# A change to a kernel

A Trainium2 kernel in Tile. Each change is traced through the code before it is run; then its result is given, and at the end why.

## The inputs

From the reference program:

~~~python
D_MODEL = 1024
BATCH = 1
SEQ = 512
DEPTH = 1
BLOCK = 128
EPS = 1e-6
MLA_HEADS = 8
MLA_NOPE = 64
MLA_ROPE = 32
MLA_V = 64
MLA_KV_RANK = 256
ROPE_THETA = 10000.0
DIL_PATTERNS = ((128, 1), (512, 4), (2048, 16))
N_DIL_GROUPS = 3
DIL_HEADS = 8
DIL_HEAD_DIM = 64
N_EXPERT_GROUPS = 4
EXPERTS_PER_GROUP = 8
N_EXPERTS = N_EXPERT_GROUPS * EXPERTS_PER_GROUP
TOP_K_EXPERT = 2
D_FF_EXPERT = 256
MLA_Q_COLS = MLA_HEADS * (MLA_NOPE + MLA_ROPE)
DIL_COLS = 3 * N_DIL_GROUPS * DIL_HEADS * DIL_HEAD_DIM
GATE_COLS = 2 * D_MODEL
IN_COLS = MLA_Q_COLS + MLA_KV_RANK + MLA_ROPE + DIL_COLS + GATE_COLS
DEPTH_2 = 2
HEAD_DIM = 64
MOBA_HEADS = 8
SB_HEADS = 8
MOBA_WIDTH = MOBA_HEADS * HEAD_DIM
SB_WIDTH = SB_HEADS * HEAD_DIM
ATTN_IN = 3 * (MOBA_WIDTH + SB_WIDTH)
ATTN_OUT = MOBA_WIDTH + SB_WIDTH
MOBA_BLOCK = 256
MOBA_TOPK = 3
MOBA_Q_CHUNK = 32
SB_Q_BLOCK = 128
ROPE_THETA_2 = 500000.0
ROPE_DIMS = HEAD_DIM // 4
GDN_HEADS = 8
GDN_HEAD_DIM = 128
GDN_CONV = 4
def setup_inputs(seed=0):
    out = dict(first_inputs(seed))
    for name, value in second_inputs(seed + 1).items():
        if name != "x":
            out[name + "_2"] = value
    return out
def setup_inputs(seed=0):
    import zlib
    import numpy as np
    out = dict(_drawn_inputs(seed))
    spreads = {}
    factors = {'norm_attn': 4.388,
     'b_gate': 8.0,
     'norm_ckv': 5.895,
     'q_norm_mla': 8.0,
     'k_norm_mla': 8.0,
     'q_norm_dil': 8.0,
     'k_norm_dil': 5.146,
     'b_router_group': 59.16,
     'b_router_expert': 21.522,
     'norm_mix_g_2': 3.19,
     'norm_ffn_g_2': 13.592,
     'gdn_norm_g_2': 26.694,
     'norm_ffn': 5.57}
    for name, (base, spread) in spreads.items():
        noise = np.random.default_rng([zlib.crc32(name.encode()), seed]).standard_normal(out[name].shape)
        drawn = base * np.exp(spread * noise) if base else spread * noise
        out[name] = jnp.asarray(drawn.astype(out[name].dtype))
    for name, factor in factors.items():
        out[name] = (out[name] * factor).astype(out[name].dtype)
    return out
~~~

## The kernel

This version passes the check below. Parts that the changes do not touch are left out, as marked.

~~~python
import math
from contextlib import ExitStack
from itertools import zip_longest
import numpy as np
import concourse.bass as bass
import concourse.tile as tile
from concourse import mybir
F32 = mybir.dt.float32
F32R = mybir.dt.float32r
BF = mybir.dt.bfloat16
I32 = mybir.dt.int32
AF = mybir.ActivationFunctionType
OP = mybir.AluOpType
# ... lines 14 to 18 left out
NT = 4
D = 1024
KD = 8
def shape_constants():
# ... lines 23 to 46 left out
    at = {}
# ... lines 48 to 55 left out
class Model:
    def __init__(self, tc, I, out):
        self.tc, self.nc, self.I, self.out = tc, tc.nc, I, out
        self.slots = 64
# ... lines 60 to 71 left out
    def ps(self, tag, name=None, bufs=None, dt=F32, shape=(128, 512)):
        return self.psum.tile(list(shape), dt, name=name or tag, tag=tag,
                              bufs=bufs or {"acc": 3, "s": 2, "t": 2, "o": 1}[tag])
# ... lines 75 to 80 left out
        raw = cut(self.wraw.tile([128, 1024], F32, name="wraw"))
# ... lines 82 to 107 left out
    def proj_tok(self, w, c0, ncols, nk, lhs, consume, tail=3, keep=0):
# ... lines 109 to 117 left out
            accs = {t: self.ps("acc" if t < 3 else "s", name=f"acc{t}") for t in range(NT)}
# ... lines 119 to 125 left out
                accs[t] = self.ps("acc", name="acc")
# ... lines 127 to 146 left out
    def rsqrt_mean(self, pool, ss, n, width, name):
        nc = self.nc
        ms = pool.tile([128, width], F32, name=name + "m")
        rs = pool.tile([128, width], F32, name=name + "r")
# ... lines 151 to 153 left out
    def norm_tile(self, pool, h, src, grow):
# ... lines 155 to 157 left out
        rs = self.rsqrt_mean(pool, ss, D, 1, "nt_")
        nc.vector.scalar_tensor_tensor(h, src, rs[:, :1], grow, op0=OP.mult, op1=OP.mult)
        return rs
    def norm_T(self, pool, t, src, A, B, dst, bufs=2):
# ... lines 162 to 167 left out
        rs = self.rsqrt_mean(self.small, ss, D, 1, "nt_")
# ... lines 169 to 214 left out
        nc.scalar.activation(c, r, AF.Sin, scale=-1.0, bias=self.halfpi[:, :1])
        return s, c
    def run(self, at):
        tc, nc, I = self.tc, self.nc, self.I
        self.at = at
        with ExitStack() as ctx:
            E = self.E = ctx.enter_context
            cp = self.cp = E(tc.tile_pool(name="const", bufs=1))
            self.wraw = E(tc.tile_pool(name="wraw", bufs=3))
            self.whl = E(tc.tile_pool(name="whl", bufs=4))
            self.small = E(tc.tile_pool(name="small", bufs=2))
# ... lines 226 to 229 left out
            self.hp = self.hctx.enter_context(tc.tile_pool(name="hT", bufs=1))
# ... lines 231 to 244 left out
            self.one = cp.tile([128, 1], F32, name="one")
# ... lines 246 to 306 left out
    def first_mix(self):
        tc, nc, I = self.tc, self.nc, self.I
# ... lines 309 to 312 left out
        right = dict(side="right", reuse_waits="tile")
        lhs = lambda k, t: (hh[:, k, t * 128:(t + 1) * 128], hl[:, k, t * 128:(t + 1) * 128])
        rhs = lambda k: (hh[:, k], hl[:, k])
        with ExitStack() as ctx:
            E = ctx.enter_context
            kp = E(tc.tile_pool(name="keep", bufs=1, **right))
            oA = (kp.tile([128, 4, T], F32R, name="oAh"), kp.tile([128, 4, T], F32R, name="oAl"))
            with tc.tile_pool(name="nrm", bufs=2, **right) as np_:
# ... lines 321 to 329 left out
            dp = left.enter_context(tc.tile_pool(name="dil", bufs=2, reuse_waits="tile"))
            dil = Dilated(self, ap, dp, w_in, H)
            with tc.tile_pool(name="soft", bufs=1, reuse_waits="tile") as sp:
# ... lines 333 to 336 left out
            with tc.tile_pool(name="dilq", bufs=1, **right) as qp:
# ... lines 338 to 356 left out
                    ps = self.ps("acc", name="gps")
# ... lines 358 to 365 left out
            with tc.tile_pool(name="dilr", bufs=1, **right) as rp:
                dil.combine(rp, oB)
            X = self.new_x()
# ... lines 369 to 371 left out
            mp = E(tc.tile_pool(name="merge", bufs=2, **right))
            M = self.new_h()
# ... lines 374 to 391 left out
        r = self.wraw.tile([128, 1024], F32, name="wraw")[:n, :128]
# ... lines 393 to 402 left out
        nc, I = self.nc, self.I
        m = self.wraw.tile([128, 1024], F32, name="wraw")[:, :I["masks"].shape[1]]
# ... lines 405 to 424 left out
        nc, I = self.nc, self.I
# ... lines 426 to 428 left out
            raw = self.wraw.tile([128, 1024], F32, name="wraw")
# ... lines 430 to 440 left out
                nc.tensor.matmul(p[32 * g:32 * g + 32, :256], self.cst("ones")[:, :32],
                                 self.acc_ada[:, g * 256:(g + 1) * 256], start=True, stop=True)
# ... lines 443 to 466 left out
    def ada_norm(self, pool, l, part, t, bufs=2):
# ... lines 468 to 471 left out
    def add_out(self, pool, w, nk, lhs, gate, after):
        nc, X = self.nc, self.X
        for c in range(2):
            sl = slice(c * 512, c * 512 + 512)
            def consume(t, ps):
# ... lines 477 to 482 left out
    def second_mix(self):
        tc, nc, I, X = self.tc, self.nc, self.I, self.X
        right = dict(side="right", reuse_waits="tile")
        w_in = I["attn_w_in_2"][0]
        with tc.tile_pool(name="nrm2", bufs=2, **right) as np_:
# ... lines 488 to 492 left out
        with ExitStack() as ctx:
            E = ctx.enter_context
# ... lines 495 to 503 left out
            mp = mctx.enter_context(tc.tile_pool(name="moba", bufs=1, **right))
            wp = mctx.enter_context(tc.tile_pool(name="mobaw", bufs=2, **right))
# ... lines 506 to 521 left out
            def roped(a, evict):
                def consume(t, ps):
# ... lines 524 to 548 left out
            def v_proj(a):
                V = self.new_v(ap)
                def consume(t, ps):
# ... lines 552 to 554 left out
            V = v_proj(2)
# ... lines 556 to 569 left out
                    ps = self.ps("acc", name="sps")
# ... lines 571 to 582 left out
            V = v_proj(5)
# ... lines 584 to 609 left out
            tp = E(tc.tile_pool(name="attn", bufs=2, reuse_waits="tile"))
# ... lines 611 to 617 left out
    def stick_pair(self, ap, sp, q, k, V, p, oB):
        nc = self.nc
        banks = [[(0, 0)], [(1, 0)], [(0, 1), (0, 3)], [(1, 1), (1, 3)], [(0, 2), (1, 2)]]
        Z, at = [], {}
        for b, jobs in enumerate(banks):
            z = self.ps(("acc", "s", "acc", "s", "acc")[b], name="Z")
# ... lines 624 to 658 left out
        for b, jobs in enumerate(banks):
            for s, j in jobs:
                _, o, n = at[s, j]
# ... lines 662 to 676 left out
    def ffn(self, l, after):
        tc, nc, I = self.tc, self.nc, self.I
        right = dict(side="right", reuse_waits="tile")
# ... lines 680 to 683 left out
        with tc.tile_pool(name="hid", bufs=1, **right) as hp, tc.tile_pool(name="hidw", bufs=2, **right) as wp:
# ... lines 685 to 687 left out
            for f in range(NF):
# ... lines 689 to 695 left out
                for j in range(2):
# ... lines 697 to 702 left out
                    self.proj_feat(u, KD, rhs, p)
                    ps.append(p)
                s = wp.tile([128, T], F32, name="ao")
# ... lines 706 to 709 left out
            self.add_out(wp, I["ffn_w_out_2"][l], NF,
# ... lines 711 to 713 left out
    def gdn(self):
        tc, nc, I = self.tc, self.nc, self.I
        right = dict(side="right", reuse_waits="tile")
# ... lines 717 to 719 left out
        NH, C = 8, 128
        xd = self.dram.tile([128, NT, D], F32, name="xd")
        nc.sync.dma_start(xd, self.X)
        self.xctx.close()
        rowd = self.dram.tile([2, NH, T], F32, name="rowd")
        with ExitStack() as ctx:
            E = ctx.enter_context
            mp = E(tc.tile_pool(name="gmain", bufs=1, **right))
            tile_ = lambda nm: mp.tile([128, NH, T], F32, name=nm)
            K, Q, V, X = (tile_(n) for n in ("gk", "gq", "gv", "gx"))
            sp = E(tc.tile_pool(name="gsmall", bufs=1, **right))
            lp = E(tc.tile_pool(name="glev", bufs=1, **right))
# ... lines 732 to 746 left out
            raw = self.wraw.tile([128, 1024], F32, name="wraw")[:, :128].rearrange("p (k n) -> p k n", k=KD)
            nc.sync.dma_start(raw, w_in[:, 4096:4112].rearrange("(k p) n -> p k n", p=128))
            uh = self.whl.tile([128, 1024], F32R, name="whi")[:, :128].rearrange("p (k n) -> p k n", k=KD)
            ul = self.whl.tile([128, 1024], F32R, name="wlo")[:, :128].rearrange("p (k n) -> p k n", k=KD)
# ... lines 751 to 753 left out
            for h in range(3):
                u = self.unit(w_in[:, (8 + h) * 128:(9 + h) * 128].rearrange("(k p) n -> p k n", p=128), KD, 128)
                first.append((u, self.ps("acc", name="gps")))
            self.feat_start(first + [((uh, ul), gab[:16])], KD, rhs)
# ... lines 758 to 764 left out
            def decay():
# ... lines 766 to 771 left out
                nc.vector.tensor_tensor(xs[:, :, :8], pv[:, :, :8], dtb[:, None, :].to_broadcast([128, NT, 8]), op=OP.add)
                nc.vector.tensor_scalar(xs[:, :, 8:], pv[:, :, 8:], -1.0, None, op0=OP.mult)
                nc.scalar.activation(sf, xs, AF.Abs)
                nc.scalar.activation(sf, sf, AF.Exp, scale=-1.0)
                nc.scalar.activation(sf, sf, AF.Ln, bias=self.one[:, :1])
                nc.vector.scalar_tensor_tensor(sf, xs, 0.0, sf, op0=OP.max, op1=OP.add)
                nc.scalar.activation(beta, lbeta, AF.Exp, scale=-1.0)
                g = small("gg")
                nc.vector.scalar_tensor_tensor(g, sf[:, :, :8], -1.0, ea[:, None, :].to_broadcast([128, NT, 8]),
# ... lines 781 to 783 left out
                nc.tensor.matmul(ps[:, 32:64], self.cst("ones"), flat(g), start=True, stop=True)
# ... lines 785 to 795 left out
            def proj(f, consume):
                if f in first:
                    return consume(first[f])
                u = self.unit(w_in[:, f * 128:(f + 1) * 128].rearrange("(k p) n -> p k n", p=128), KD, 128)
                ps = self.ps("acc", name="gps")
                self.proj_feat(u, KD, rhs, ps)
                consume(ps)
            def conved(f, dst):
                def consume(ps):
                    y = cw.tile([128, T], F32, name="gy")
                    w = lambda i: conv[:, i * 24 + f:i * 24 + f + 1]
                    nc.scalar.activation(y, ps, AF.Copy, scale=w(3))
# ... lines 808 to 811 left out
                proj(f, consume)
            def with_norms(f0, dst, extra, between=None):
                SS = self.ps("o", name="gss")
                sqs = []
                for h in range(NH):
# ... lines 817 to 819 left out
                    sqs.append(sq)
# ... lines 821 to 841 left out
            def expo(e, col):
                self.masked = nc.gpsimd.tensor_tensor(e, e, mask[:, None, :].to_broadcast([128, 4, C]), op=OP.add)
# ... lines 844 to 883 left out
            def substitute(count):
                for j in steps[:count]:
                    n = 32 - j
                    tv = V[:, 4, j % 2 * 256:][:, :j * n].rearrange("p (i m) -> p i m", i=j)
                    nc.vector.tensor_tensor(tv, U[:, :j, j:j + 1].to_broadcast([128, j, n]),
                                            W[:, j:j + 1, j:].to_broadcast([128, j, n]), op=OP.mult)
                    nc.vector.tensor_tensor(W[:, :j, j:], W[:, :j, j:], tv, op=OP.subtract)
                del steps[:count]
            Xv = X.rearrange("p h (n c) -> p h n c", n=NT)
            with tc.issue_after(self.masked.ins):
                nc.gpsimd.memset(X, 0.0)
# ... lines 895 to 904 left out
            def between(h):
# ... lines 906 to 908 left out
                elif h < 6:
# ... lines 910 to 924 left out
            def merge(h):
# ... lines 926 to 933 left out
                nc.scalar.activation(u, v4(p), AF.Copy)
# ... lines 935 to 947 left out
                nc.scalar.activation(u[hi, :, lo], p[hi, :, lo], AF.Copy)
# ... lines 949 to 953 left out
            def merges(*heads):
                for _ in zip_longest(*(merge(h) for h in heads)):
# ... lines 956 to 958 left out
            for i, h in enumerate(order):
# ... lines 960 to 964 left out
                nc.scalar.activation(V[:, h], p, AF.Copy)
# ... lines 966 to 972 left out
            Z = BT
            def gate(h):
                def consume(ps):
# ... lines 976 to 978 left out
                proj(24 + h, consume)
            rp = E(tc.tile_pool(name="grec", bufs=2, **right))
            S = E(tc.tile_pool(name="gS", bufs=1, **right)).tile([128, NH, C], F32, name="gS")
            h4 = lambda p: p.rearrange("p (h c) -> p h c", h=4)
            def chunk(n, h0):
                ch = slice(n * C, (n + 1) * C)
                hs = range(h0, h0 + 4)
                e = rp.tile([128, 4, C], F32, name="gea2")
                nc.gpsimd.dma_start(e, drow(1, h0, n * C, [[T, 4], [1, C]]))
                expo(e, lambda i: col[:, n, h0 + i:h0 + i + 1])
                KQ = self.ps("acc", name="gKQ")
                for i, h in enumerate(hs):
                    nc.tensor.matmul(h4(KQ)[:, i], K[:, h, ch], Q[:, h, ch], start=True, stop=True)
                at = rp.tile([128, 4, C], F32, name="gat")
                nc.vector.tensor_tensor(at, h4(KQ), e, op=OP.mult)
                if n:
                    KS = self.ps("s", name="gKS")
                    r = rp.tile([128, 4, C], F32, name="gr")
# ... lines 997 to 1004 left out
                vn = rp.tile([128, 4, C], F32, name="gvn")
                nc.vector.tensor_tensor(vn, h4(VN), beta[:, n, h0:h0 + 4, None].to_broadcast([128, 4, C]), op=OP.mult)
                if n < NT - 1:
# ... lines 1008 to 1010 left out
                    kt = rp.tile([128, 4, C], F32, name="gkt")
                    nc.vector.tensor_tensor(kt, h4(p), kd[:, n, h0:h0 + 4, None].to_broadcast([128, 4, C]), op=OP.mult)
# ... lines 1013 to 1017 left out
                if n:
                    for i, h in enumerate(hs):
                        nc.scalar.activation(o[:, i], h4(QS)[:, i], AF.Copy, scale=eq[:, n, h:h + 1])
                if n < NT - 1:
                    SU = self.ps("acc", name="gSU")
# ... lines 1023 to 1030 left out
                AV = self.ps("acc", name="gAV")
                for i, h in enumerate(hs):
                    nc.tensor.matmul(h4(AV)[:, i], at[:, i], vn[:, i], start=True, stop=True)
                if n:
                    nc.vector.tensor_tensor(o, o, h4(AV), op=OP.add)
                else:
                    nc.scalar.activation(o, h4(AV), AF.Copy)
            def level(n, h0):
                o = Vv[:, h0:h0 + 4, n]
                sq = rp.tile([128, 4, C], F32, name="gr")
                nc.scalar.activation(sq, o, AF.Square)
                ss = rp.tile([128, 4], F32, name="goss")
                nc.vector.tensor_reduce(ss, sq, axis=AX.X, op=OP.add)
                rs = self.rsqrt_mean(rp, ss, C, 4, "go")
                nc.gpsimd.tensor_tensor(o, o, rs[:, :, None].to_broadcast([128, 4, C]), op=OP.mult)
# ... lines 1046 to 1080 left out
            M = self.new_h()
# ... lines 1082 to 1091 left out
        X = self.new_x(side="right")
        hctx = ExitStack()
        self.hp = hctx.enter_context(tc.tile_pool(name="hT2", bufs=1, **right))
        for t in range(NT):
            nc.sync.dma_start(X[:, t], xd[:, t])
        with tc.tile_pool(name="gout", bufs=1, **right) as op_:
            row = self.mod_row(op_, 1, 2, "gate")
            self.add_out(op_, I["gdn_w_out_2"][0], KD,
# ... lines 1100 to 1103 left out
    def new_x(self, **where):
        self.xctx = ExitStack()
        self.X = self.xctx.enter_context(
            self.tc.tile_pool(name="X", bufs=1, reuse_waits="tile", **where)).tile([128, NT, D], F32, name="X")
        return self.X
    def finish(self, pool, t):
        nc, I = self.nc, self.I
        if t == 0:
            self.fin = [x.bitcast(F32).rearrange("p k n -> p (k n)") for x in self.new_h()]
            self.fg = self.bcast_row(self.adap, I["final_norm_g_2"], D, "adaacc")
        h = self.fin[t // 2][:, t % 2 * D:(t % 2 + 1) * D]
        halves = [slice(c * 512, c * 512 + 512) for c in range(2)]
        ss = [self.small.tile([128, 1], F32, name="nt_s") for c in range(2)]
        for c, sl in enumerate(halves):
            nc.scalar.activation(h[:, sl], self.X[:, t, sl], AF.Square, accum_out=ss[c])
        s = self.small.tile([128, 1], F32, name="nss")
        nc.gpsimd.tensor_tensor(s, ss[0], ss[1], op=OP.add)
        rs = self.rsqrt_mean(self.small, s, D, 1, "nt_")
        for sl in halves:
            nc.vector.scalar_tensor_tensor(h[:, sl], self.X[:, t, sl], rs[:, :1], self.fg[:, sl], op0=OP.mult, op1=OP.mult)
            nc.sync.dma_start(self.out[0, t * 128:(t + 1) * 128, sl], h[:, sl])
    def moe(self):
        tc, nc, I, X = self.tc, self.nc, self.I, self.X
        right = dict(side="right", reuse_waits="tile")
        SL = self.slots
        NP, NR = 16, 8
        NS = 13
        self.ada_rate = 0
        M = self.M
        h2d = self.dram.tile([T, D], F32, name="h2d")
        with ExitStack() as ctx:
            E = ctx.enter_context
# ... lines 1136 to 1141 stand in the diff
            fetched = {}
            slots = {8: [rawp.tile([128, 2, 1024], F32, name="eraw") for z in range(NR)],
# ... lines 1144 to 1150 stand in the diff
            queue += [(t, 0, "y") for t in range(NT)]
            size = lambda u: 8 if u[0] in "gy" else 4
            def load(raw, e, u, n):
                part = lambda nm: e(nm).rearrange("(p k) n -> p (k n)", p=128)[:, u:u + n]
                if len(raw.shape) > 2:
                    for j, nm in enumerate(("w_gate", "w_up")):
                        nc.sync.dma_start(raw[:, j], part(nm))
                    return raw.rearrange("p j (k n) -> p k j n", n=256)
                nc.sync.dma_start(raw, part("w_down"))
                return raw.rearrange("p (c n) -> p c n", c=2)
            def gather(x, at):
                nc.gpsimd.indirect_dma_start(
                    out=x, out_offset=None, in_=h2d, in_offset=bass.IndirectOffsetOnAxis(ap=at, axis=0),
                    bounds_check=T - 1, oob_is_err=False)
                return x
            def fetch():
                for job in list(queue):
                    q, i, u = job
                    free = slots[size(u)]
                    if u == "y":
                        free = [r for r in free if not any(r is x for x in kept)]
                    if not free or u == "x" and not routed or u == "y" and len(sent) < NS:
                        continue
                    queue.remove(job)
                    raw = free[0]
                    slots[size(u)] = [r for r in slots[size(u)] if r is not raw]
                    if u == "y":
                        for j in range(2):
                            r = (j * NT + q) * 128
                            nc.sync.dma_start(raw[:, j], self.yd[r:r + 128, :])
                        got = raw
                    elif u == "x":
                        got = gather(raw, gidx[:, q:q + 1])
                    else:
# ... lines 1185 to 1190 stand in the diff
                    return [fetched[q, i, f"d{u - 4}"][1] for i in range(2)]
# ... lines 1192 to 1198 stand in the diff
                fetch()
            grow = self.bcast_row(one, I["norm_ffn"][0], D, "mgrow")
            wr = one.tile([128, KD, 36], F32, name="wr")
            nc.gpsimd.dma_start(wr[:, :, :4], I["w_router_group"][0].rearrange("(k p) n -> p k n", p=128))
            nc.gpsimd.dma_start(wr[:, :, 4:], I["w_router_expert"][0].rearrange("(k p) n -> p k n", p=128))
            gc = self.col(one, I["norm_ffn"][0], 128, KD, "gc")
            nc.vector.tensor_tensor(wr, wr, gc[:, :, None].to_broadcast([128, KD, 36]), op=OP.mult)
            br = one.tile([128, 36], F32, name="br")
            for dst, a in ((br[:, :4], I["b_router_group"][0]), (br[:, 4:], I["b_router_expert"][0])):
                nc.gpsimd.dma_start(dst, bass.AP(tensor=a.tensor, offset=a.offset, ap=[[0, 128], [1, a.shape[0]]]))
            iota, tok = self.cst("iota"), self.cst("tok")
            lg = one.tile([128, NT, 4 + 4 + 32], F32, name="lg")
            nc.vector.memset(lg[:, :, :4], -3e38)
            gm = one.tile([128, NT, 8], F32, name="gm")
            ex = one.tile([128, NT, 8], F32, name="ex")
            oh = kp.tile([128, NT, 2, 32], F32, name="ohe")
            both = one.tile([128, NT, 32], F32, name="both")
# ... lines 1216 to 1221 stand in the diff
                if SL < 64:
                    nc.vector.memset(at, 0.0)
                if w:
                    rw = pool.tile([128, 1], F32, name="rw", bufs=3)
                    nc.vector.tensor_scalar(rw, r, float(-w * SL), None, op0=OP.add)
                    r = rw
                nc.vector.tensor_scalar(at[:, :SL], iota[:, :SL], r, val, op0=OP.is_equal, op1=OP.mult)
                return at
            def gather_rows(pool, w, t, ps, val):
                for j in range(2):
                    at = slot_row(pool, w, t, j, val(j))
# ... lines 1233 to 1238 stand in the diff
                nc.gpsimd.dma_start(h2d[t * 128:(t + 1) * 128, :], h)
                def rest():
                    hT = rp.tile([128, KD, 128], F32, name="h2T")
                    for half in range(2):
                        p = self.ps("t", name="h2p")
                        for k in range(4):
                            c = (half * 4 + k) * 128
                            nc.tensor.transpose(p[:, k * 128:(k + 1) * 128], X[:, t, c:c + 128], self.ident)
                        pv = p.rearrange("p (k n) -> p k n", k=4)
                        if half:
                            nc.scalar.activation(hT[:, 4:], pv, AF.Copy)
# ... lines 1250 to 1252 left out
                    for k in range(KD):
                        nc.tensor.matmul(ps[:, :36], hT[:, k], wr[:, k], start=k == 0, stop=k == KD - 1)
                    pr = rps[:, 32 * t:32 * t + 32]
                    if t:
                        nc.tensor.matmul(pr, self.cst("ones"), pre[:, t - 1], start=True, stop=False)
                    tile_ = lambda n, shape, dt=F32: rp.tile([128] + shape, dt, name=n)
                    nc.vector.scalar_tensor_tensor(lg[:, t, 4:], ps[:, :36], rs[:, :1], br, op0=OP.mult, op1=OP.add)
# ... lines 1260 to 1265 left out
                    nc.vector.tensor_scalar(out, iota[:, 4:8], gif[:, :1], -3e38, op0=OP.not_equal, op1=OP.mult)
                    em = tile_("em", [4, 8])
                    nc.vector.tensor_tensor(em, lg[:, t, 8:].rearrange("p (g i) -> p g i", g=4),
                                            out[:, :, None].to_broadcast([128, 4, 8]), op=OP.add)
# ... lines 1270 to 1272 left out
                    nc.vector.max_index(ei, ex[:, t], em)
                    eif = tile_("eif", [2])
                    nc.vector.tensor_copy(eif, ei[:, :2])
                    nc.vector.tensor_tensor(oh[:, t], iota[:, None, :32].to_broadcast([128, 2, 32]),
                                            eif[:, :, None].to_broadcast([128, 2, 32]), op=OP.is_equal)
                    nc.vector.tensor_tensor(both[:, t], oh[:, t, 0], oh[:, t, 1], op=OP.add)
                    if t:
                        nc.vector.tensor_tensor(pre[:, t], pre[:, t - 1], both[:, t], op=OP.add)
# ... lines 1281 to 1286 stand in the diff
                    gather_rows(rp, 0, t, tps[:, :16], lambda j: tok[:, t + NT * j:t + NT * j + 1])
                return rest
            for c in range(2):
                sl = slice(c * 512, c * 512 + 512)
                def consume(t, ps):
                    nc.vector.tensor_tensor(X[:, t, sl], X[:, t, sl], ps, op=OP.add)
                    if c and t == 0:
# ... lines 1294 to 1300 stand in the diff
            slots[4] += [self.whl.tile([128, 1024], F32, name=n) for i in range(4) for n in ("whi", "wlo")]
            fetch()
            self.flush()
            def tokens(ps, gidx, gf, to=None):
                nc.vector.tensor_scalar(gf, ps, 0.0, 1e6, op0=OP.is_equal, op1=OP.mult)
                nc.vector.scalar_tensor_tensor(gf, ps, -1.0, gf, op0=OP.add, op1=OP.add)
                if to is not None:
                    nc.vector.tensor_copy(to, gf)
                    second = one.tile([128, 16], F32, name="second")
# ... lines 1310 to 1318 left out
            nc.tensor.matmul(total, self.cst("ones"), pre[:, NT - 1], start=True, stop=True)
            most = kp.tile([128, 1], F32, name="most")
            nc.vector.reduce_max(most, total, axis=AX.X)
            mosti = kp.tile([128, 1], I32, name="mosti")
            nc.vector.tensor_copy(mosti, most)
            ng = one.tile([128, NT, 1], F32, name="ng")
            nc.vector.tensor_scalar(ng, gm[:, :, :1], -1.0, None, op0=OP.mult)
            gs = one.tile([128, NT], F32, name="gs")
            ge = one.tile([128, NT, 4], F32, name="ge")
            for t in range(NT):
                nc.scalar.activation(ge[:, t], lg[:, t, 4:8], AF.Exp, bias=ng[:, t, :], accum_out=gs[:, t:t + 1])
            e2 = one.tile([128, NT], F32, name="e2")
            nc.vector.tensor_tensor(e2, ex[:, :, 1], ex[:, :, 0], op=OP.subtract)
            nc.scalar.activation(e2, e2, AF.Exp)
            dn = one.tile([128, NT], F32, name="dn")
# ... lines 1334 to 1336 left out
            nc.vector.tensor_tensor(cw[:, 1], cw[:, 0], e2, op=OP.mult)
            tp.close()
            wp = E(tc.tile_pool(name="moew", bufs=2, **right))
            bp = E(tc.tile_pool(name="moeb", bufs=1, **right))
            span = bp.tile([128, T], F32, name="span")
            def pair(get, then, gf_, wg_, to_=None):
                if to_ is None:
                    oh = wp.tile([128, T], F32R, name="oh", bufs=1)
# ... lines 1345 to 1352 stand in the diff
                    pv = p.rearrange("p (k n) -> p k n", k=4)
                    if half:
                        nc.vector.tensor_copy(xT[:, 4:], pv)
                    else:
                        nc.scalar.activation(xT[:, :4], pv, AF.Copy)
                then("x")
                yield
                def products(out, a, k, us, kk, start, stop):
# ... lines 1361 to 1363 left out
                ps = self.ps("acc", name="eps_")
                for u in range(4):
                    us = get(u)
                    for kk in range(2):
                        k = 2 * u + kk
                        products(ps, xT, k, us, kk, k == 0, k == KD - 1)
# ... lines 1370 to 1372 left out
                sg = wp.tile([128, 256], F32, name="sg", bufs=1)
# ... lines 1374 to 1379 left out
                eT = wp.tile([128, 2, 128], F32, name="eT", bufs=1)
                nc.scalar.activation(eT, p[:, :256].rearrange("p (k n) -> p k n", k=2), AF.Copy)
# ... lines 1382 to 1389 left out
                if to_ is not None:
                    y = wp.tile([128, D], F32, name="y")
                    nc.scalar.activation(y[:, :512], py[0], AF.Copy, scale=wg_)
                    nc.vector.tensor_scalar(y[:, 512:], py[1], wg_, None, op0=OP.mult)
                    nc.gpsimd.indirect_dma_start(
                        out=self.yd, out_offset=bass.IndirectOffsetOnAxis(ap=to_, axis=0), in_=y, in_offset=None,
                        bounds_check=2 * T - 1, oob_is_err=False)
                    sent.append(True)
                    return
                yh = wp.tile([128, 2, 512], F32R, name="yh", bufs=1)
                yl = wp.tile([128, 2, 512], F32R, name="yl", bufs=1)
                for c in range(2):
                    nc.scalar.activation(yh[:, c], py[c], AF.Copy, scale=wg_)
# ... lines 1403 to 1405 left out
                for t in range(NT):
                    for c in range(2):
                        ps = self.ps("acc", name="cps")
# ... lines 1409 to 1411 left out
                        nc.vector.tensor_tensor(X[:, t, sl], X[:, t, sl], ps, op=OP.add)
# ... lines 1413 to 1415 left out
            for t in range(NT):
                nc.vector.tensor_scalar(span[:, t * 128:t * 128 + 128], iota, 128.0 * t, None, op0=OP.add)
            with tc.If(cnt > SL):
                with tc.tile_pool(name="ovf", bufs=1, side="right") as fp:
                    for w in range(1, T // SL):
                        tabs = [fp.tile([128, 16], dt, name=n) for n, dt in (("fg", I32), ("fs", F32), ("fw", F32))]
# ... lines 1422 to 1428 left out
                        with tc.For_i(0, NP) as q:
# ... lines 1430 to 1432 left out
                            raw = lambda: self.wraw.tile([128, 1024], F32, name="wraw")
# ... lines 1434 to 1437 left out
                                load(raw(), w(i), 1024 * (u - 4), 1024) for i in range(2)]
                            for _ in pair(get, lambda u: None, *cols[1:]):
                                pass
            nc.scalar.activation(most, most, AF.Silu)
            for t in range(NT):
                gather_rows(bp, 0, t, tps[:, 16:32], weight(t))
            nc.vector.tensor_copy(wgt, tps[:, 16:32])
            before, now = iter(()), None
# ... lines 1446 to 1453 stand in the diff
                                  *(v[:, q:q + 1] for v in (gf, wgt, dest)[:3 if q < NS else 2]))
            for q in range(NP + 1):
                now = now or make(q)
                if q == 0:
                    go(now), go(now)
                after = make(q + 1) if q < NP - 1 else iter(())
                for g in (after, now, before, now, before, now, before, now, after, before, before, before):
                    go(g)
                before, now = now, after
                if q == NP - 1:
                    for t in range(NT):
                        y = take(t, "y")
                        for j in range(2):
                            nc.vector.tensor_tensor(X[:, t], X[:, t], y[:, j], op=OP.add)
                        done(t, "y")
    def mla(self, ap, sp, w_in, lhs, oA, right, dil):
        tc, nc, I = self.tc, self.nc, self.I
        with tc.tile_pool(name="mla", bufs=1, **right) as mp, tc.tile_pool(name="mlaw", bufs=2, **right) as wp, \
                tc.tile_pool(name="more", bufs=1, **right) as self.more:
            gkv = self.bcast_row(mp, I["norm_ckv"][0], 256, "gkv")
            zero = self.adap.tile([128, D], F32, name="adaacc")
            nc.gpsimd.memset(zero, 0.0)
            self.yd = self.dram.tile([2 * T, D], F32, name="yd")
# ... lines 1477 to 1480 left out
            def ckv_consume(t, ps):
                junk = wp.tile([128, 4, 96], F32, name="qsq").rearrange("p h d -> p (h d)")[:, :256]
                ss = wp.tile([128, 1], F32, name="css")
                nc.scalar.activation(junk, ps[:, :256], AF.Square, accum_out=ss)
                nc.scalar.activation(kr[:, t], ps[:, 256:288], AF.Copy)
                nc.scalar.activation(junk[:, :32], kr[:, t], AF.Square, accum_out=krs[:, t:t + 1])
                rs = self.rsqrt_mean(wp, ss, 256, 1, "c")
                cn = wp.tile([128, 4, 96], F32, name="qx").rearrange("p h d -> p (h d)")[:, :256]
                nc.vector.scalar_tensor_tensor(cn, ps[:, :256], rs[:, :1], gkv, op0=OP.mult, op1=OP.mult)
# ... lines 1490 to 1497 left out
            self.proj_tok(w_in, 768, 288, KD, lhs, ckv_consume, keep=1)
# ... lines 1499 to 1510 left out
            for nm in ("q", "k"):
                g = self.bcast_row(mp, I[nm + "_norm_mla"][0], 96, "g" + nm)
                rope[nm] = tabs = [mp.tile([128, NT, 32], F32, name=f"rt{nm}{i}") for i in range(2)]
                for tb, src in zip(tabs, (cs, sn)):
                    for z in range(2):
                        lo = 64 + 16 * z
                        nc.vector.tensor_tensor(tb[:, :, 16 * z:16 * z + 16], src,
                                                g[:, None, lo:lo + 16].to_broadcast([128, NT, 16]), op=OP.mult)
# ... lines 1519 to 1524 left out
            V = self.new_v(ap)
            def heads_T(x, nh, h0, t, dst, gc):
# ... lines 1527 to 1529 left out
                nc.scalar.activation(dst[:, h0:h0 + nh, t * 128:(t + 1) * 128],
                                     p[:96].rearrange("p (h n) -> p h n", h=nh), AF.Copy, scale=gc[:, :1])
            def q_chunk(c, qT):
                def consume(t, ps):
                    x = wp.tile([128, 4, 96], F32, name="qx")
                    v = ps[:, :384].rearrange("p (h d) -> p h d", h=4)
                    nc.scalar.activation(x, v, AF.Copy)
                    sq = wp.tile([128, 4, 96], F32, name="qsq")
                    nc.scalar.activation(sq, x, AF.Square)
                    ss = wp.tile([128, 4], F32, name="qss")
                    nc.vector.tensor_reduce(ss, sq, axis=AX.X, op=OP.add)
                    rs = self.rsqrt_mean(wp, ss, 96, 4, "q")
                    nc.vector.tensor_tensor(x, x, rs[:, :, None].to_broadcast([128, 4, 96]), op=OP.mult)
                    self.rope_tok(nc.gpsimd, wp, x[:, :, 64:], *(r[:, t, None, :].to_broadcast([128, 4, 32]) for r in rope["q"]))
                    return lambda: heads_T(x, 4, 0, t, qT, gcol["q"])
                self.proj_tok(w_in, 384 * c, 384, KD, lhs, consume, keep=1)
            def kv_chunk(c, kT):
                def consume(t, ps):
                    v = ps.rearrange("p (h d) -> p h d", h=4)
                    nc.scalar.activation(V[:, t, 4 * c:4 * c + 4], v[:, :, 64:], AF.Copy)
                    x = wp.tile([128, 4, 96], F32, name="qx")
                    nc.scalar.activation(x[:, :, :64], v[:, :, :64], AF.Copy)
                    sq = wp.tile([128, 4, 96], F32, name="qsq")
                    nc.scalar.activation(sq[:, :, :64], x[:, :, :64], AF.Square)
                    ss = wp.tile([128, 4], F32, name="qss")
                    nc.vector.tensor_reduce(ss, sq[:, :, :64], axis=AX.X, op=OP.add)
                    nc.vector.tensor_scalar(ss, ss, krs[:, t:t + 1], None, op0=OP.add)
                    rs = self.rsqrt_mean(wp, ss, 96, 4, "q")
                    nc.vector.tensor_tensor(x[:, :, :64], x[:, :, :64], rs[:, :, None].to_broadcast([128, 4, 64]), op=OP.mult)
                    nc.vector.tensor_tensor(x[:, :, 64:], kr[:, t, None, :].to_broadcast([128, 4, 32]),
                                            rs[:, :, None].to_broadcast([128, 4, 32]), op=OP.mult)
                    return lambda: heads_T(x, 4, 0, t, kT, gcol["k"])
                clhs = lambda k, t: (cT[0][:, k, t * 128:(t + 1) * 128], cT[1][:, k, t * 128:(t + 1) * 128])
                self.proj_tok(I["w_ukv"][0], 512 * c, 512, 2, clhs, consume, keep=1)
# ... lines 1564 to 1584 left out
class Dilated:
    def __init__(self, M, ap, dp, w_in, H):
        self.M, self.ap, self.dp, self.w_in, self.H = M, ap, dp, w_in, H
        nc, cp, I = M.nc, M.cp, M.I
        self.qT, self.kT, self.V = {}, {}, {}
    def load_gains(self):
        nc, I = self.M.nc, self.M.I
# ... lines 1592 to 1598 left out
        M, nc = self.M, self.M.nc
# ... lines 1600 to 1611 left out
    def normed(self, g, a, evict):
        M, nc, dp = self.M, self.M.nc, self.dp
        def consume(t, ps):
# ... lines 1615 to 1618 left out
            nc.vector.tensor_reduce(ss, sq, axis=AX.X, op=OP.add)
            rs = M.rsqrt_mean(dp, ss, 64, 8, "d")
            x = dp.tile([128, 8, 64], F32, name="dx")
            nc.vector.tensor_tensor(x, v, rs[:, :, None].to_broadcast([128, 8, 64]), op=OP.mult)
# ... lines 1623 to 1629 left out
        M.proj_tok(self.w_in, 1056 + (a * 3 + g) * 512, 512, KD, self.lhs(g), consume, keep=1)
    def q(self, g, pool):
# ... lines 1632 to 1637 left out
        def evict(t, p):
            sl = slice(t * 128, t * 128 + 128)
            nc.scalar.activation(q[:64, :, 0, sl], p[:64], AF.Copy, scale=self.gains[:64, 0, g:g + 1])
            nc.vector.tensor_scalar(q[64:, :, 1, sl], p[64:], self.gains[64:, 0, g:g + 1], None, op0=OP.mult)
        self.normed(g, 0, evict)
    def k(self, g):
        nc = self.M.nc
        k = self.kT[g] = self.dp.tile([128, 4, T], F32, name="dk", bufs=1)
        def evict(t, p):
            nc.scalar.activation(k[:, :, t * 128:t * 128 + 128], p, AF.Copy, scale=self.gains[:, 1, g:g + 1])
        self.normed(g, 1, evict)
    def v(self, g):
        M, nc = self.M, self.M.nc
        V = self.V[g] = M.new_v(self.ap)
        def consume(t, ps):
            nc.scalar.activation(V[:, t].rearrange("p h d -> p (h d)"), ps, AF.Copy)
        M.proj_tok(self.w_in, 1056 + (6 + g) * 512, 512, KD, self.lhs(g), consume)
# ... lines 1655 to 1660 left out
    def pair(self, g, p):
        M, nc, dp, ap = self.M, self.M.nc, self.dp, self.ap
# ... lines 1663 to 1668 left out
        for job in jobs:
# ... lines 1670 to 1680 left out
            nc.vector.reduce_max(mx[:, :nj], Sv, axis=AX.X)
# ... lines 1682 to 1695 left out
            for j, (s, i) in enumerate(job):
                for b in range(n // 128):
                    z = len(blocks)
                    nc.tensor.transpose(PT[:, z * 128:(z + 1) * 128], Pv[:, j, b * 128:(b + 1) * 128], M.ident)
                    blocks.append((s, i, i - (n // 128 - 1) + b))
# ... lines 1701 to 1711 left out
    def combine(self, bp, oB):
        M, nc = self.M, self.M.nc
# ... lines 1714 to 1721 left out
        nc.vector.tensor_tensor(w, m, mx[:, None].to_broadcast([128, 3, NT, 8]), op=OP.subtract)
# ... lines 1723 to 1729 left out
        nc.vector.tensor_tensor(w, w, z[:, None].to_broadcast([128, 3, NT, 8]), op=OP.mult)
        oT = self.oT
        for p in range(4):
            for g in range(3):
                r = bp.tile([128, NT, 2, 64], F32, name="drep", bufs=3)
                src = w[:, g, :, 2 * p:2 * p + 2, None].to_broadcast([128, NT, 2, 64])
                if g % 2:
                    nc.vector.tensor_copy(r, src)
                else:
                    nc.scalar.activation(r, src, AF.Copy)
# ... lines 1740 to 1746 left out
_INS = ["x", "positions", "norm_attn", "w_in", "b_gate", "norm_ckv", "w_ukv", "q_norm_mla", "k_norm_mla",
        "q_norm_dil", "k_norm_dil", "w_o_mla", "w_o_dil", "w_out", "norm_ffn", "w_router_group",
# ... lines 1749 to 1752 left out
def kernel(**inputs):
    import concourse.bacc as bacc
    from concourse.bass_utils import run_bass_kernel_spmd
    consts, at = shape_constants()
    nc = bacc.Bacc("TRN2", target_bir_lowering=False, num_devices=1)
    arrays, I = {}, {}
    for name in _INS + list(consts):
        a = np.ascontiguousarray(consts[name] if name in consts else inputs[name])
        arrays[f"in_{name}_dram"] = a
        I[name] = nc.dram_tensor(f"in_{name}_dram", a.shape, mybir.dt.from_np(a.dtype), kind="ExternalInput").ap()
    out = nc.dram_tensor("out_0_dram", (1, T, D), F32, kind="ExternalOutput").ap()
    with tile.TileContext(nc) as tc:
        Model(tc, I, out).run(at)
    r = run_bass_kernel_spmd(nc, [arrays], core_ids=[0])
    return r.results[0]["out_0_dram"]
~~~

## The check

Each version is built for the chip and then run in the instruction-level simulator with its race detector on. The run must end, and the outputs must be finite and agree with the reference within bounds. A version can fail by a data race, a semaphore race, a deadlock, NaN or inf, wrong values, a read of memory that it has not written, or a refusal by the build. The simulator fills memory that was never written with NaN and refuses most reads of bytes that still belong to an earlier tile. Tile gives a tile its slot at its first write; tiles of one tag take their slots in the order in which the code first writes them, while other ready work may be reordered; a deadlock over slots is found when the kernel is built.

## Change 1, to the kernel above

~~~diff
--- before.py
+++ after.py
@@ -1136,6 +1136,7 @@
             kp = E(tc.tile_pool(name="moek", bufs=1, **right))
             rawp = E(tc.tile_pool(name="moeraw", bufs=NR, **right))
             one4 = E(tc.tile_pool(name="moerow", bufs=1, **right))
+            xp = E(tc.tile_pool(name="moex", bufs=2, **right))
             tp = ExitStack()
             rp = tp.enter_context(tc.tile_pool(name="rout", bufs=2, **right))
             one = tp.enter_context(tc.tile_pool(name="rout1", bufs=1, **right))
@@ -1144,7 +1145,7 @@
                      4: [one4.tile([128, 1024], F32, name="erow")]}
             queue, kept, routed, sent = [], [], [], []
             for q in range(NP + 1):
-                if 2 < q < NP - 1:
+                if 3 < q < NP - 1:
                     queue.append((q + 1, 0, "x"))
                 queue += [(q - z, i, u) for z, u in ((0, "g0"), (1, "d0"), (0, "g1"), (1, "d1"))
                           for i in range(2) if 0 <= q - z < NP]
@@ -1185,6 +1186,8 @@
                         got = load(raw, lambda nm: I[nm][0][2 * q + i], 1024 * int(u[1]), 1024)
                     fetched[q, i, u] = raw, got
             def take(q, u):
+                if (q, u) == (0, "x"):
+                    return None
                 if u in ("x", "y"):
                     return fetched[q, 0, u][1]
                 if u > 3:
@@ -1192,7 +1195,7 @@
                 r = u % 2 * 2
                 return [fetched[q, i, f"g{u // 2}"][1][:, r:r + 2] for i in range(2)]
             def done(q, u):
-                if u in (0, 2):
+                if u in (0, 2) or (q, u) == (0, "x"):
                     return
                 name = {1: "g0", 3: "g1", 4: "d0", 5: "d1"}.get(u, u)
                 slots[size(name)] += [fetched.pop((q, i, name))[0] for i in range(1 if name in ("x", "y") else 2)]
@@ -1216,6 +1219,10 @@
             pre = one.tile([128, NT, 32], F32, name="pre")
             rank = kp.tile([128, NT, 2], F32, name="rank")
             rps, tps = self.ps("o", name="rps"), self.ps("s", name="tps")
+            gk = one.tile([128, KD], F32, name="gk")
+            nc.gpsimd.dma_start(gk, I["norm_ffn"][0].rearrange("(p k) -> p k", k=KD))
+            xT0 = xp.tile([128, KD, 128], F32, name="xT")
+            x0, placed = [], []
             def slot_row(pool, w, t, j, val):
                 at = pool.tile([128, 64], F32, name="at", bufs=3)
                 r = rank[:, t, j:j + 1]
@@ -1233,6 +1240,32 @@
                     e = oh[:, t, j].rearrange("p (q i) -> p i q", i=2)
                     for i in range(2):
                         nc.tensor.matmul(ps[64 * i:64 * i + 64], at, e[:, i], start=j + t == 0, stop=j + t == NT)
+            def first_tokens(t, rs, pr):
+                w = rp.tile([128, 2], F32, name="fw")
+                nc.vector.tensor_scalar(w, both[:, t, :2], rs[:, :1], None, op0=OP.mult)
+                at = rp.tile([128, 2], F32, name="fr")
+                nc.vector.tensor_copy(at, pr[:, :2])
+                ones = rp.tile([128, 2, 64], F32, name="fo")
+                if SL < 64:
+                    nc.vector.memset(ones, 0.0)
+                for i in range(2):
+                    nc.vector.tensor_scalar(ones[:, i, :SL], iota[:, :SL], at[:, i:i + 1], w[:, i:i + 1],
+                                            op0=OP.is_equal, op1=OP.mult)
+                placed.append(ones.rearrange("p i s -> p (i s)"))
+                if t == 0:
+                    return
+                if t == 1:
+                    x0.extend(self.ps("acc", name="xp0") for half in range(2))
+                for z in range(0 if t == 1 else t, t + 1):
+                    for k in range(KD):
+                        nc.tensor.matmul(x0[k // 4][:, k % 4 * 128:k % 4 * 128 + 128], X[:, z, k::8], placed[z],
+                                         start=(z, k % 4) == (0, 0), stop=(z, k % 4) == (NT - 1, 3))
+                if t < NT - 1:
+                    return
+                for k in range(4):
+                    nc.scalar.activation(xT0[:, k], x0[0][:, k * 128:k * 128 + 128], AF.Copy, scale=gk[:, k:k + 1])
+                nc.vector.tensor_tensor(xT0[:, 4:], x0[1].rearrange("p (k n) -> p k n", k=4),
+                                        gk[:, 4:, None].to_broadcast([128, 4, 128]), op=OP.mult)
             def route(t):
                 h = rp.tile([128, D], F32, name="nh")
                 rs = self.norm_tile(rp, h, X[:, t], grow)
@@ -1281,6 +1314,7 @@
                     else:
                         nc.vector.tensor_copy(pre[:, 0], both[:, 0])
                     nc.tensor.matmul(pr, self.cst("below"), both[:, t], start=t == 0, stop=True)
+                    first_tokens(t, rs, pr)
                     rm = tile_("rm", [2, 32])
                     nc.vector.tensor_tensor(rm, oh[:, t], pr[:, None, :].to_broadcast([128, 2, 32]), op=OP.mult)
                     nc.vector.tensor_reduce(rank[:, t], rm, axis=AX.X, op=OP.add)
@@ -1294,7 +1328,8 @@
                         fetch()
                     return route(t) if c else None
                 self.proj_tok(I["w_out"][0], c * 512, 512, KD,
-                              lambda k, t: (M[0][:, k, t * 128:(t + 1) * 128], M[1][:, k, t * 128:(t + 1) * 128]), consume)
+                              lambda k, t: (M[0][:, k, t * 128:(t + 1) * 128], M[1][:, k, t * 128:(t + 1) * 128]), consume,
+                              4 if c else 3)
             kept += [v[:, 2 * i:2 * i + 2] for v in (self.hp.tile([128, 4, 1024], F32, name=n) for n in ("hhi", "hlo"))
                      for i in range(2)]
             slots[8] += kept
@@ -1345,8 +1380,13 @@
                     nc.gpsimd.tensor_scalar(oh, span, gf_, None, op0=OP.is_equal)
                 yield
                 x = get("x")
-                xT = wp.tile([128, KD, 128], F32, name="xT")
-                for half in range(2):
+                if x is None:
+                    xT = xT0
+                elif to_ is None:
+                    xT = wp.tile([128, D], F32, name="y").rearrange("p (k n) -> p k n", k=KD)
+                else:
+                    xT = xp.tile([128, KD, 128], F32, name="xT")
+                for half in range(0 if x is None else 2):
                     p = self.ps("t", name="xp")
                     for k in range(4):
                         nc.tensor.transpose(p[:, k * 128:k * 128 + 128], x[:, half * 4 + k::8], self.ident)
@@ -1446,8 +1486,8 @@
             go = lambda g: next(g, None)
             xg = bp.tile([128, 1024], F32, name="xg")
             nc.gpsimd.memset(xg, 0.0)
-            slots[4] += [self.wraw.tile([128, 1024], F32, name="wraw") for _ in range(3)] + [xg]
-            queue[:0] = [(q, 0, "x") for q in range(4)]
+            slots[4] += [xg] + [self.wraw.tile([128, 1024], F32, name="wraw") for _ in range(3)]
+            queue[:0] = [(q, 0, "x") for q in range(1, 5)]
             routed.append(True)
             fetch()
             make = lambda q: pair(lambda u: take(q, u), lambda u: done(q, u),
~~~

### Trace

1. Hunks in order.
   - New pool `xp` (tag `xT`, bufs=2, 2 x 4 KiB a partition), opened before `tp`.
   - Queue: `3 < q` replaces `2 < q` for the "x" jobs.
   - `take` returns None for (0,"x"); `done` returns early for it.
   - New tiles `gk` in `one` and `xT0` in `xp`, with lists `x0`, `placed`.
   - `first_tokens`: tags `fw`, `fr`, `fo` in `rp`, two PSUM `acc` tiles, matmuls out of `X`.
   - A call to it in `rest`, after the `below` matmul.
   - `proj_tok` gets 4 for `tail` when c is 1.
   - `pair`: xT is `xT0`, an `xp` tile or a `y`-tagged `wp` tile; transposes are skipped for None.
   - `slots[4]` order has `xg` first; the prepended gathers are 1 to 4.

2. Is the job list complete? The prefix is x1..x4. The loop adds `(q + 1, 0, "x")` for q = 4..14, so x5..x15. Each of 1..15 occurs once, and `take` answers 0 with None. `done` with (0,"x") pops nothing, matching the absent entry, and frees no slot, so omitting its fetch loses no load.

3. Can a fetched entry be missing when taken? `slots[4]` has erow plus eight whl tiles before routing. Unrouted x jobs are skipped, so nine d loads fill them: four of pair 0, four of pair 1, and d0(2) for i=0. Then xg and three wraw tiles take x1..x4. The rest of the size-4 queue reads d0(2) i1, d1(2) twice, x5, d0(3). Retiring d(0) frees four slots and loads exactly d0(2) i1, d1(2) twice and x5, before pair 2 or 5 needs them. In the old order x0's release loaded x4, then d(0)'s four loaded the same jobs, so the state after pair 0 is identical. In the middle, x(q) and four d's retire while x(q+4) or later loads. At the end x15 was queued at q=14. No lookup fails.

4. Which memory do the gathers use? Rows with index beyond `T - 1` are skipped. xg is memset first and now receives x1; the three wraw tiles receive x2, x3, x4. The same four buffers as before take the first four gathers, and x5 goes to a slot a d load has filled. No new unwritten buffer enters. Unused rows of pair 0 are now zeros from the matmul.

5. Is the transposed layout right? The old code transposes `x[:, half * 4 + k::8]`, so xT[p,k,n] is feature 8p+k of row n. New: stationary `X[:, z, k::8]` is [128 tokens, 128 features], moving `placed[z]` is [128 tokens, 128 slots]; the product at [p,n] is feature 8p+k summed over tokens. Column block `k % 4 * 128` in bank `k // 4` becomes `xT0[:, k]`. `gk` by "(p k) -> p k" holds gain 8p+k, and scales as `scale=gk[:, k:k + 1]` or the broadcast. The layout matches.

6. Are the tokens right? `w` is both[:, t, :2] times rs, nonzero only for tokens of expert 0 or 1. `at` copies `pr[:, :2]`, the count of earlier tokens per expert. The old rank is the `oh`-weighted sum of the same `pr`, compared with the same iota. `ones[:, i]` covers slots 64i..64i+63, matching `ps[64 * i:64 * i + 64]` and the `(q i)` split, where pair 0 holds experts 0 and 1. h is X times rs times the gain, so rs in `w` and `gk` afterwards reproduce it. Slots at or above SL match nothing, as in `slot_row`.

7. Do accumulation bits hold? In each bank only (z, k%4) = (0,0) has start: k=0 for the first, k=4 for the second. The Trainium skill's PSUM page says this clears the bits of the whole bank on the written quadrants; outputs use all 128 partitions. Blocks 1..3 at z=0 therefore overwrite and set their bits. At t=1 the loop does z=0 then z=1; t=2 and t=3 add. No other start hits these banks while the tiles live. Stop falls only on the last block, and the page says last_mm has no effect.

8. Operand legality. `fr`, `fw`, `gk`, `rs` are fp32 pointer scalars in SBUF, and the two in one tensor_scalar share a dtype, as the VectorE page requires. The tensor_tensor has one PSUM input. The matmul output is 128 columns in one bank. DMA of `gk` goes to SBUF. All are permitted.

9. Do rotating tiles survive? `fo` has two slots: placed[0] and placed[1] are both read at t=1; placed[2] reuses the first afterwards, placed[3] the second. `rs` was already read in the same `rest` by the `lg` line. `both[:, t]` is written just before the `below` matmul. X[:, t] has both halves added before `rest(t)`; the later X additions of moe stand after it in code, so Tile orders them.

10. Can `acc` starve? x0 takes two of three banks from rest(1) to rest(3), and its readers are in rest(3). One bank remains for any remaining projection accumulator; for the logits of t=2 and 3 the tag of `ps` is left out. A single logits tile at a time is read and released before the next. The body of `proj_tok` that uses `tail` is left out, so the interleaving cannot be shown; with free slots allocated at first write, one bank serves tiles whose readers do not depend on x0. No cycle appears in printed lines, but this is a residual risk.

11. Does `xT` rotate safely? xT0 is the first `xp` tile; pair 1 takes the other slot, pair 2 waits for pair 0's products, all earlier in code. For q >= 13 and in overflow xT is a `y` tile of 1024 floats, the same size. In iteration 13 xT(13) is read by `now` steps, xT(14) is written at the ninth step and y(12) in the `before` steps. y(11) was scattered in iteration 12. At most two are live at each point, and waits point only to earlier readers. It closes.

12. Space. Moe phase: wp loses the two xT slots and xp gains them, so nothing grows. Routing phase: xp's 8 KiB and about 1.2 KiB are added, where nothing of wp or bp yet stands. Full totals need left-out pools; the old moe phase already had xT's 8 KiB beside y, oh, yh, yl, span and xg, so routing gains a load comparable to that. No overflow can be shown.

13. Weighing: indices, slots, values and bits all close. The riskiest new access is the x0 pair held across three `rest` calls; its start condition keeps the sums right and the third bank keeps work flowing. Left-out tail handling and the routing space total remain the doubts. The forecast is a pass.

Verdict before the run: it passes the check (chance of passing: 77 in 100).

### Result

The version passed the check. It also gave the right result on a Trainium2 chip.

## Why change 1 passed

A near version deadlocked:

~~~text
DeadlockException: Deadlock detected!
Tile xT_6331 (needed by I-6199, BassTileConditionalBlock from kernel.py::1448) is waiting for a slot of tag 'xT' (without tag= or offset=, a tile's tag is its name) of pool 'moex' (bufs=2); only 1 of that tag's slots is held (by xT_5526), but this control-flow block can't start until as many are free as its body uses.
If the tiles on a line above must be live at the same time, raise bufs= for their tag or give some of them another tag.
  line 1794, in kernel: with tile.TileContext(nc) as tc:
~~~

From that version to this one (the hunks that bear on the fault; 4 others are left out):

~~~diff
--- before.py
+++ after.py
@@ -1376,5 +1381,10 @@
                 yield
                 x = get("x")
-                xT = xT0 if x is None else xp.tile([128, KD, 128], F32, name="xT")
+                if x is None:
+                    xT = xT0
+                elif to_ is None:
+                    xT = wp.tile([128, D], F32, name="y").rearrange("p (k n) -> p k n", k=KD)
+                else:
+                    xT = xp.tile([128, KD, 128], F32, name="xT")
                 for half in range(0 if x is None else 2):
                     p = self.ps("t", name="xp")
~~~

The tightest spot is the overflow branch. `xT0` is written during routing, before `with tc.If(cnt > SL):`, and read only by pair 0, which is traced after that block and whose products go into an `acc` tile, a tag that the block's own pairs write first in code, so it holds one of the two `moex` slots across the block. The branch also calls `pair`, without `to_`, and `elif to_ is None:` gives that call `xT = wp.tile([128, D], F32, name="y")` instead of an `xp` tile. The printed code writes no other `y` tile before the block: those belong to pairs made later.

The near version drew every non-None `xT` from `xp`. Its message says the conditional block waits for tag `xT` of pool `moex` with bufs=2, one slot held by `xT_5526`; the only tile of that tag that the printed code makes before the block is `xT0`. The rule, from the message, is that the block cannot start until as many slots are free as its body uses. One free slot was too few, and the holder's last reader comes after the block.

A separate risk is closed by `start=(z, k % 4) == (0, 0)`: one clear per bank. The PSUM page of the Trainium skill says a first matmul clears the bits of the whole bank on the quadrants it writes.

The trace in hindsight. The forecast was right. Step 11 decided the case: it records "For q >= 13 and in overflow xT is a `y` tile", which is the fact that matters. It argued only from rotation and earlier readers, though, and did not ask what the conditional block needs free while `xT0` is held; step 13 ranked the `x0` pair as riskiest instead.

Recounts agree: nine early size-4 slots, x5 to x15 in the loop, about 1.2 KiB of small tiles. Step 3's release order and step 11's step-by-step liveness rest on left-out yields (the `go` order releases x1 in the ninth step of iteration 0, so step 3's "exactly" holds only if pair 0's d loads retire before that), step 10 on left-out `proj_tok` lines, and step 12 on totals that are not printed. The pass settles the doubts on bank starvation and space.

To carry over. When a tile is written before a Tile conditional block and read after it by work that cannot be reordered ahead of it, check that the block's body does not need the slot that this tile holds in the same tag. Count the free slots at block entry, besides checking the rotation among later readers.
